# A change to a kernel

A Trainium2 kernel in raw Bass. Each change is traced through the code before it is run; then its result is given, and at the end why.

## The inputs

From the reference program:

~~~python
D_MODEL = 1024
BATCH = 1
SEQ = 256
DEPTH = 2
DEC_BATCH = 8
DEC_SEQ = 4
PAST_LEN = 256
PAGE_SIZE = 128
HEAD_DIM = 64
BLK = 128
ROPE_THETA = 10000.0
LN_EPS = 1e-5
RMS_EPS = 1e-6
TINY = 1e-30
ALPHA = (2 * DEPTH) ** 0.25
BETA = (8 * DEPTH) ** -0.25
N_EVEN = (DEPTH + 1) // 2
N_ODD = DEPTH // 2
HG_HEADS = 8
HG_DK = 64
HG_DV = 64
HG_CHUNK = 64
NSA_HEADS = 8
NSA_KV_HEADS = 2
NSA_GROUP = NSA_HEADS // NSA_KV_HEADS
CMP_BLOCK = 32
SEL_BLOCK = 64
SEL_RATIO = SEL_BLOCK // CMP_BLOCK
SEL_TOPN = 8
SEL_FORCE = 1e4
NSA_WINDOW = 512
EVEN_SPLITS = (HG_HEADS * HG_DK, HG_HEADS * HG_DK, HG_HEADS * HG_DV, HG_HEADS * HG_DV,
               NSA_HEADS * HEAD_DIM, 2 * NSA_KV_HEADS * HEAD_DIM, 2 * NSA_KV_HEADS * HEAD_DIM,
               2 * NSA_KV_HEADS * HEAD_DIM, 3 * NSA_HEADS)
EVEN_IN = sum(EVEN_SPLITS)
EVEN_MIX = HG_HEADS * HG_DV + NSA_HEADS * HEAD_DIM
DIL_HEADS = 16
DIL_CONFIGS = ((128, 1), (512, 4), (2048, 16))
DIL_MAX_WINDOW = 2048
PEER_HEADS = 8
~~~

The reference program's inputs, by name, type and shape:

~~~text
x_prompt: float32 [1, 256, 1024]
x_sample: float32 [8, 4, 1024]
state_hgrn: float32 [1, 8, 8, 64, 64]
cache_cmp_kv: float32 [1, 20, 128, 2, 2, 64]
cache_slc_kv: float32 [1, 20, 128, 2, 2, 64]
cache_win_kv: float32 [1, 8, 256, 2, 2, 64]
cache_dil_kv: float32 [1, 8, 256, 2, 16, 64]
page_table: int32 [8, 2]
hg_gamma: float32 [3, 512]
even_w_in: float32 [1, 1024, 3352]
even_w_out: float32 [1, 1024, 1024]
hg_norm_g: float32 [1, 512]
nsa_cmp_pe: float32 [1, 32, 2, 64]
odd_w_in: float32 [1, 1024, 3072]
odd_w_out: float32 [1, 1024, 1024]
ln_mix_g: float32 [2, 1024]
ln_mix_b: float32 [2, 1024]
peer_w_q: float32 [2, 1024, 2048]
peer_sub_keys: float32 [2, 8, 2, 128, 128]
peer_u: float32 [2, 16384, 1024]
peer_v: float32 [2, 16384, 1024]
ln_ffn_g: float32 [2, 1024]
ln_ffn_b: float32 [2, 1024]
~~~

## The kernel

This version passes the check below. Parts that the changes do not touch are left out, as marked.

~~~python
from contextlib import ExitStack
import numpy as np
import concourse.bass as bass
from concourse import mybir
F32 = mybir.dt.float32
U32 = mybir.dt.uint32
I32 = mybir.dt.int32
ALU = mybir.AluOpType
ACT = mybir.ActivationFunctionType
AX = mybir.AxisListType.X
D = 1024
KC = D // 128
SEQ = 256
DEC_B, DEC_T = 8, 4
NS = DEC_B * DEC_T
PAST = 256
PAGE = 128
NPG = PAST // PAGE
NTOK = SEQ + NS
ROWS = (128, 128, NS)
TILES = len(ROWS)
# ... lines 22 to 27 left out
KV, GR = 2, 4
NBLK = PAST // 32
# ... lines 30 to 32 left out
HP = HEADS // 2
DIL = ((128, 1), (512, 4), (2048, 16))
PH, PK, NK = 8, 16, 128
# ... lines 36 to 38 left out
PAIRS = PK + (PK - 1) * SHORT
RING = 8
GROUP = 2
# ... lines 42 to 44 left out
def shape_constants():
# ... lines 46 to 82 left out
    parts = dict(
# ... lines 84 to 98 left out
class Steps:
    def __init__(self, k, eng, name):
        self.sem, self.eng, self.n = k.sem(name), eng, 0
    def __call__(self, ins):
        self.n += 1
        ins.then_inc(self.sem, 1)
        self.eng.wait_ge(self.sem, self.n)
class Core:
# ... lines 107 to 113 stand in the diff
        self.const = self.sbuf("const", list(CONST.shape))
        self.ps = ctx.enter_context(nc.psum_tensor("ps", [128, 8, 512], F32))
    def sem(self, name, role=None):
        if self.side and role:
            key = (role, self.side_set)
            if key not in self.side_sems:
                self.side_sems[key] = self.nc.alloc_semaphore(f"side{self.side_set}_{role}")
                self.stage_sems.append(self.side_sems[key])
            self.side_taken.append(self.side_sems[key])
            return self.side_sems[key]
# ... lines 124 to 128 left out
        self.n_stored += 1
        sp.dma_start(dst, src).then_inc(self.stored, 16)
    def wait_for_stores(self, sp):
# ... lines 132 to 138 stand in the diff
        self.nc.clear_and_free_semaphores(self.stage_sems)
        self.stage_sems = []
        self.nc.all_engine_barrier()
        self.dve_steps.n = 0
        self.dve_steps.sem = self.sem("dve_steps")
# ... lines 144 to 164 left out
def load_inputs(k, x_prompt, x_sample, const):
    nc = k.nc
    loaded = k.sem("loaded")
    with nc.Block() as block:
        @block.sync
        def _(sp):
            sp.dma_start(k.const[:, :], const).then_inc(loaded, 16)
            sp.dma_start(k.x[:, 0:2, :], x_prompt.rearrange("o (t p) d -> p (o t) d", p=128)).then_inc(loaded, 16)
            sp.dma_start(k.x[0:NS, 2, :], x_sample.rearrange("b t d -> (b t) d")).then_inc(loaded, 16)
# ... lines 174 to 180 stand in the diff
            self.parts[engine] = part
        return keep
    def run(self, name, eng):
        count = 0
        if name in self.parts:
            for _ in self.parts[name](eng):
                count += 1
                yield
            assert count == self.ticks, (count, self.ticks)
        else:
            for _ in range(self.ticks):
                yield
def alone(k, *stages, scalar=None, following=()):
    with k.nc.Block() as block:
        @block.tensor
        def _(pe):
            for stage in stages:
                for _ in stage.run("tensor", pe):
                    pass
        @block.vector
        def _(dve):
            for stage in stages:
                for _ in stage.run("vector", dve):
                    pass
        @block.scalar
        def _(act):
            for stage in scalar or stages:
                for _ in stage.run("scalar", act):
                    pass
        @block.gpsimd
        def _(pool):
            for stage in stages:
                if "gpsimd" in stage.parts:
                    stage.parts["gpsimd"](pool)
        @block.sync
        def _(sp):
            for part in ("early loads", "sync"):
                for stage in stages:
                    if part in stage.parts:
                        stage.parts[part](sp)
            for stage in following:
                stage.parts.pop("early loads")(sp)
ALL_BANKS = tuple(range(8))
SIDE_BANKS = tuple(range(2, 8))
def transposes(k, name, groups, banks=ALL_BANKS, loads=(), early=False):
    nc, nb = k.nc, len(banks)
# ... lines 227 to 234 stand in the diff
        if len(dst.shape) == 3:
            return flat.rearrange("p (a b) -> p a b", b=dst.shape[2])
        return flat
    @stage.on("early loads" if early else "sync")
    def _(sp):
        for dst, src in loads:
            sp.dma_start(dst, src).then_inc(loaded, 16)
    @stage.on("tensor")
    def _(pe):
        if loads:
            pe.wait_ge(loaded, 16 * len(loads))
        for i, (srcs, dst) in enumerate(groups):
# ... lines 247 to 252 left out
            last.then_inc(turned, 1)
            yield
        yield
    def take_out(eng, side):
        done, copy = outs[side]
        yield
        for i in range(len(groups)):
            if i % 2 == side:
                eng.wait_ge(turned, i + 1)
                copy(groups[i][1], out_view(i)).then_inc(done, 1)
# ... lines 263 to 266 left out
def transpose_x(k, name, tiles=(0, 1, 2), banks=ALL_BANKS):
    groups = []
# ... lines 269 to 273 left out
def project_rows(k, name, w, widths, out, wbuf, tiles=(0, 1, 2), banks=ALL_BANKS):
# ... lines 275 to 277 left out
    landed = [k.sem(name, f"w_landed{i}") for i in range(slots)]
    half_done, product, v_out, s_out = [k.sem(name, n) for n in ("half_done", "product", "v_out", "s_out")]
    n_t = len(tiles)
    loads = [(j, half) for j in range(len(widths)) for half in range(2)]
    jobs = [(j, t) for j in range(len(widths)) for t in tiles]
    ticks = []
# ... lines 284 to 289 left out
    stage = Stage(k, len(ticks), 1.0)
    def load(sp, i):
        j, half = loads[i]
        sp.dma_start(wbuf[:, i % slots, :, 0:widths[j]], w_v[:, 4 * half:4 * half + 4, starts[j]:starts[j] + widths[j]])\
          .then_inc(landed[i % slots], 16)
    @stage.on("early loads")
    def _(sp):
        for i in range(slots):
            load(sp, i)
    @stage.on("sync")
    def _(sp):
        for i in range(slots, len(loads)):
            sp.wait_ge(half_done, n_t * (i - slots + 1))
            load(sp, i)
    @stage.on("tensor")
    def _(pe):
        for tick in ticks:
            for what, *rest in tick:
                if what == "multiply":
                    j, half, t, sub = rest
                    i, load = jobs.index((j, t)), 2 * j + half
# ... lines 311 to 333 left out
def project_wide(k, name, w, groups, out, wbuf, t, banks):
# ... lines 335 to 338 left out
    pieces, ticks, jobs, after = [], [], [], []
# ... lines 340 to 350 left out
    for at, base, n_j, done in after:
# ... lines 352 to 354 left out
    stage = Stage(k, len(ticks), 1.0)
    def load(sp, i):
        c0, n_c, at, width = pieces[i]
        sp.dma_start(wbuf[:, i % slots, :].rearrange("p (c n) -> p c n", n=width), w_v[:, c0:c0 + n_c, at:at + width])\
          .then_inc(landed[i % slots], 16)
    @stage.on("early loads")
    def _(sp):
        for i in range(slots):
            load(sp, i)
    @stage.on("sync")
    def _(sp):
        for i in range(slots, len(pieces)):
            sp.wait_ge(piece_done, i - slots + 1)
            load(sp, i)
# ... lines 369 to 386 left out
    def take_out(eng, side, done, copy):
        for tick in ticks:
            for what, *rest in tick:
                if what == "leave" and rest[0] % 2 == side:
                    job, ready = rest
# ... lines 392 to 397 left out
def project_cols(k, name, w, n, outT, wbuf, toks=(slice(0, NTOK),), banks=ALL_BANKS, by=("vector", "scalar")):
# ... lines 399 to 403 left out
    landed = [k.sem(name, f"w_landed{i}") for i in range(slots)]
    product = k.sem(name, "product")
    outs = [k.sem(name, {"vector": "v_out", "scalar": "s_out"}[engine]) for engine in by]
    n_cols, n_by = n // 128, len(by)
    stage = Stage(k, 2 * n_cols + 1, 0.7 + n_tok / 256)
    def load(sp, j):
        sp.dma_start(wbuf[:, j % slots, :, :], w_v[:, :, 256 * j:256 * (j + 1)]).then_inc(landed[j % slots], 16)
    @stage.on("early loads")
    def _(sp):
        for j in range(slots):
            load(sp, j)
    @stage.on("sync")
    def _(sp):
        for j in range(slots, n // 256):
            sp.wait_ge(product, 2 * (j - slots + 1))
            load(sp, j)
    @stage.on("tensor")
    def _(pe):
        for i in range(n_cols):
# ... lines 423 to 425 left out
            if i >= nb:
                pe.wait_ge(outs[(i - nb) % n_by], (i - nb) // n_by + 1)
# ... lines 428 to 438 left out
    def take_out(eng, side, done, copy):
        for _ in range(2):
            yield
        for i in range(n_cols):
            if i % n_by == side:
                eng.wait_ge(product, i + 1)
                for tok, place in zip(toks, places):
                    last = copy(outT[:, i, tok], k.bank(banks[i % nb])[:, place])
                last.then_inc(done, 1)
# ... lines 448 to 451 left out
    for side, engine in enumerate(by):
        stage.on(engine)(lambda eng, side=side, engine=engine: take_out(eng, side, outs[side], copies[engine]))
    return stage
def norm_first(k, z, stats, variance):
# ... lines 456 to 459 left out
    nc.vector.tensor_scalar(stats[:, 14:15], stats[:, 13:14], LN_EPS, None, ALU.add).then_inc(variance, 1)
def norm_second(k, z, stats):
    nc, step = k.nc, k.dve_steps
    step(nc.vector.reciprocal(stats[:, 15:16], stats[:, 15:16]))
    step(nc.vector.tensor_scalar(z, z, stats[:, 12:13], stats[:, 15:16], ALU.subtract, ALU.mult))
def norm_third(k, z, out, gain, bias):
# ... lines 466 to 472 stand in the diff
    n_t, pieces = len(tiles), KC // 2
    per = [len(w_piece(i, w[:, 0])) for i in range(pieces)]
    stage = Stage(k, pieces * n_t * 2 + 3 * n_t, 1.2)
    stage.weights[pieces * n_t * 2:] = [3.5] * (3 * n_t)
    by_tile = slots >= pieces
    order = [(i, n) for n in range(n_t) for i in range(pieces)] if by_tile else [(i, n) for i in range(pieces) for n in range(n_t)]
    def bank(n, h):
        return k.bank(banks[2 * n + h])
    def load(sp, i):
        for dst, src in w_piece(i, w[:, i % slots]):
# ... lines 483 to 488 stand in the diff
    def _(sp):
        sp.dma_start(gb[:, 0, :], gain.partition_broadcast(128)).then_inc(row_landed, 16)
        sp.dma_start(gb[:, 1, :], bias.partition_broadcast(128)).then_inc(row_landed, 16)
        for i in range(slots, pieces):
            sp.wait_ge(used, i - slots + 1)
            load(sp, i)
    @stage.on("tensor")
    def _(pe):
        for i, n in order:
            t = tiles[n]
            if n == 0:
                pe.wait_ge(landed[i % slots], 16 * sum(per[j] for j in range(i % slots, i + 1, slots)))
# ... lines 501 to 508 left out
        for _ in range(3 * n_t):
# ... lines 510 to 512 left out
        for _ in range(pieces * n_t * 2):
# ... lines 514 to 529 left out
    def _(act):
        for _ in range(pieces * n_t * 2):
            yield
        for n, t in enumerate(tiles):
            act.wait_ge(variance, n + 1)
            nc.scalar.activation(stats[0:ROWS[t], 15:16], stats[0:ROWS[t], 14:15], ACT.Sqrt).then_inc(rooted, 1)
            for _ in range(3):
                yield
    return stage
def rotate(k, src, dst, tile_rows, heads, tmp):
# ... lines 540 to 546 left out
    nc.vector.tensor_tensor(a, s[:, :, 0:half], cos, ALU.mult)
    nc.vector.tensor_tensor(b, s[:, :, half:HD], sin, ALU.mult)
    nc.vector.tensor_tensor(c, s[:, :, 0:half], sin, ALU.mult)
# ... lines 550 to 561 stand in the diff
    leaving = [i for i, it in enumerate(items) if it["leave"]]
    ticks = []
    def scores(i):
# ... lines 565 to 574 left out
    for i in range(n_items):
# ... lines 576 to 579 left out
        for r in rounds_of[i]:
            count = len(items[i]["parts"][rounds[r][1]][2])
            for at in range(0, count, 8):
                ticks.append([("values", r, at, min(at + 8, count))])
                if at == 0 and r != rounds_of[i][-1]:
# ... lines 585 to 590 stand in the diff
    def score_bank(i):
        b = pairs[i % 2]
        return k.ps[:, b:b + 2, :].rearrange("p a b -> p (a b)")
# ... lines 594 to 597 left out
    def den(i):
        return small[0:items[i]["rows"], 2, i % 3, 0:items[i]["groups"]]
    def inv(i):
        return small[0:items[i]["rows"], 3, i % 3, 0:items[i]["groups"]]
# ... lines 602 to 607 stand in the diff
                last = nc.tensor.matmul(score_bank(i)[p0:p0 + pn, c0:c0 + cn], lhsT, rhs, start=start, stop=stop)
            if b == len(items[i]["scores"]):
                last.then_inc(scored, 1)
        def turn(r):
            i, j = rounds[r]
            it = items[i]
            pe.wait_ge(ready, i + 1)
            if r >= n_tb:
                pe.wait_ge(copied, r - n_tb + 1)
            k0, kn, _ = it["parts"][j]
            for g in range(it["groups"]):
                last = nc.tensor.transpose(k.bank(turn_banks[r % n_tb])[0:kn, g * 128:g * 128 + it["rows"]],
                                           view(i)[:, g, k0:k0 + kn], k.c("ident")[0:it["rows"], 0:it["rows"]])
            last.then_inc(turned, 1)
        def values(r, a, b):
# ... lines 623 to 628 stand in the diff
                    pe.wait_ge(left, before)
            for out, lhsT, pick, start, stop in mms[a:b]:
                last = nc.tensor.matmul(out, lhsT, pick(probT[0:kn, r % 2, :]), start=start, stop=stop, skip_group_check=True)
            if b == len(mms):
                last.then_inc(summed, 1)
# ... lines 634 to 643 left out
    def _(dve):
        def mask_and_top(i):
            it = items[i]
            g, n, r = it["groups"], it["n"], it["rows"]
            dve.wait_ge(scored, i + 1)
            if i >= 3:
                dve.wait_ge(turned, rounds_of[i - 3][-1] + 1)
# ... lines 651 to 657 left out
            nc.vector.tensor_scalar(low(i), top(i), LEAST, -SCALE, ALU.max, ALU.mult).then_inc(masked, 1)
        def normalise(i):
            it = items[i]
            g, n = it["groups"], it["n"]
            dve.wait_ge(expd, i + 1)
# ... lines 663 to 669 left out
            nc.vector.tensor_tensor(view(i), view(i), bc(inv(i), 2, n), ALU.mult).then_inc(ready, 1)
        for tick in ticks:
            for what, *rest in tick:
# ... lines 673 to 676 left out
                elif what == "leave" and rest[0] in leaving:
                    i = rest[0]
                    dve.wait_ge(summed, rounds_of[i][-1] + 1)
                    for dst, src in items[i]["leave"]:
                        last = nc.vector.tensor_copy(dst, src)
                    last.then_inc(left, 1)
            yield
    @stage.on("scalar")
    def _(act):
        def exps(i):
            act.wait_ge(masked, i + 1)
# ... lines 688 to 691 left out
            last.then_inc(expd, 1)
        def copy(r):
# ... lines 694 to 696 left out
            act.wait_ge(turned, r + 1)
            if r >= 2:
                act.wait_ge(summed, r - 1)
            nc.scalar.copy(probT[0:kn, r % 2, 0:w], k.bank(turn_banks[r % n_tb])[0:kn, 0:w]).then_inc(copied, 1)
        for tick in ticks:
            for what, *rest in tick:
                if what == "exp":
                    exps(*rest)
                elif what == "copy":
# ... lines 706 to 711 stand in the diff
class StateInputs:
    def __init__(self, k, ctx):
        self.masks = k.sbuf("level_masks", [128, len(LEVELS) + 1, 128], U32, ctx)
        self.gamma = k.sbuf("hg_gamma", [12, 128], ctx=ctx)
        self.state = k.sbuf("hg_state", [128, HG // 2, DEC_B, HD], ctx=ctx)
        self.landed, self.loads = k.sem("state_inputs_landed"), 2 + HG // 2
    def load(self, k, sp, gamma, state):
        sp.dma_start(self.gamma[:, :], gamma.rearrange("r (c p) -> (r c) p", p=128)).then_inc(self.landed, 16)
        sp.dma_start(self.masks[:, :, :], k.level_masks).then_inc(self.landed, 16)
        for c in range(HG // 2):
            sp.dma_start(self.state[:, c, :, :], state[0, :, 2 * c:2 * c + 2].rearrange("b h k v -> (h k) b v")).then_inc(self.landed, 16)
def recurrence(k, h, hT, cat, inputs, fin, new, norm_g, state_prompt, state_sample):
# ... lines 724 to 727 left out
    s = {n: k.sem("hg_" + n) for n in (
        "gamma_turned", "bounds_diff", "bounds_exp", "sigmoid", "cross_product", "spread", "state_product", "out_product",
        "state_ready", "squares", "root", "gates")}
    products, factors = [[k.sem(f"hg_{n}_tile{t}") for t in range(TILES)] for n in ("products", "factors")]
    with ExitStack() as ctx:
# ... lines 733 to 740 left out
        q_b = k.sbuf("hg_q_b", [128, C4, DEC_B, NS], ctx=ctx)
        keyT = k.sbuf("hg_keyT", [128, TILES, 512], ctx=ctx)
        v_b = k.sbuf("hg_v_b", [NS, 2, DEC_B, HD], ctx=ctx)
        with nc.Block() as block:
            @block.tensor
            def _(pe):
                pe.wait_ge(inputs.landed, 16 * inputs.loads)
                nc.tensor.transpose(k.bank(0)[:, 0:12], inputs.gamma[:, :], k.c("ident")[0:12, 0:12]).then_inc(s["gamma_turned"], 1)
            @block.scalar
            def _(act):
                nc.scalar.activation(sg[:, :, :], hT[:, :, :], ACT.Sigmoid).then_inc(s["sigmoid"], 1)
                act.wait_ge(s["bounds_diff"], 1)
                nc.scalar.activation(small[:, 16:28], small[:, 16:28], ACT.Exp).then_inc(s["bounds_exp"], 1)
# ... lines 754 to 883 left out
            def _(sp):
                sp.wait_ge(s["state_ready"], 1)
                k.store(sp, state_prompt[0, 0].rearrange("(c e) k v -> (e k) c v", e=2), fin[:, :, :])
                for c in range(C4):
                    dst = state_sample[0, :, 2 * c:2 * c + 2].rearrange("b h k v -> (h k) b v")
                    k.store(sp, dst, new[:, c])
# ... lines 890 to 898 left out
        def _(sp):
            sp.dma_start(g[:, :], norm_g.partition_broadcast(128)).then_inc(row, 16)
        @block.scalar
        def _(act):
            for t, r in enumerate(ROWS):
                nc.scalar.activation(sgate[0:r, t, :], h[0:r, t, G0:G0 + 512], ACT.Sigmoid).then_inc(s["gates"], 1)
            for t, r in enumerate(ROWS):
                act.wait_ge(s["squares"], t + 1)
                nc.scalar.activation(ms[0:r, t, 8:16], ms[0:r, t, 0:8], ACT.Sqrt).then_inc(s["root"], 1)
# ... lines 908 to 934 left out
    def __init__(self, k, ctx):
        self.rows = {n: k.sbuf("cache_" + n, [128, DEC_B, NPG, 256], ctx=ctx) for n in ("cmp", "slc", "win")}
        self.pages = k.sbuf("pages", [128, DEC_B * NPG], I32, ctx)
        self.pages_f = k.sbuf("pages_f", [128, DEC_B * NPG], ctx=ctx)
        self.index = k.sbuf("page_rows", [128, DEC_B * NPG], U32, ctx)
        self.pe = k.sbuf("cmp_pe", [32, 128], ctx=ctx)
        self.pages_in, self.index_ready, self.gathered, self.loaded = [
            k.sem(n) for n in ("pages_in", "page_rows_ready", "pages_gathered", "window_cache_in")]
    def stage(self, k, state_inputs, a):
        stage = Stage(k, 1)
        nc, step = k.nc, k.dve_steps
        @stage.on("early loads")
        def _(sp):
            sp.dma_start(self.pages[:, :], a["page_table"].rearrange("b n -> (b n)").partition_broadcast(128)).then_inc(self.pages_in, 16)
        @stage.on("sync")
        def _(sp):
            state_inputs.load(k, sp, a["hg_gamma"], a["state_hgrn"])
            sp.dma_start(self.pe[:, :], a["nsa_cmp_pe"][0].rearrange("r h d -> r (h d)")).then_inc(self.loaded, 16)
            for b in range(DEC_B):
                sp.dma_start(self.rows["win"][:, b], a["cache_win_kv"][0, b].rearrange("(n p) x h d -> p n (x h d)", p=128))\
                  .then_inc(self.loaded, 16)
        @stage.on("vector")
        def _(dve):
            dve.wait_ge(self.pages_in, 16)
            step(nc.vector.tensor_copy(self.pages_f[:, :], self.pages[:, :]))
            step(nc.vector.tensor_scalar(self.pages_f[:, :], self.pages_f[:, :], float(PAGE), k.c("row"), ALU.mult, ALU.add))
            nc.vector.tensor_copy(self.index[:, :], self.pages_f[:, :]).then_inc(self.index_ready, 1)
            yield
        @stage.on("gpsimd")
        def _(pool):
            pool.wait_ge(self.index_ready, 1)
            for n in ("cmp", "slc"):
                rows = a[f"cache_{n}_kv"][0].rearrange("n p x h d -> (n p) (x h d)")
                for j in range(DEC_B * NPG):
                    nc.gpsimd.indirect_dma_start(out=self.rows[n][:, j // NPG, j % NPG, :], out_offset=None, in_=rows,
                                                 in_offset=bass.IndirectOffsetOnAxis(ap=self.index[:, j:j + 1], axis=0))\
                      .then_inc(self.gathered, 16)
# ... lines 972 to 975 left out
def sparse_attention(k, h, catT, caches, outs):
    nc, step = k.nc, k.dve_steps
    (cmp_p, cmp_s, slc_p, slc_s, win_p, win_s) = outs
    with ExitStack() as outer:
# ... lines 980 to 983 left out
        qT = {n: k.sbuf("q_T" + n, [128, GR, NTOK], ctx=outer) for n in ("nope", "rope")}
        kT = {n: k.sbuf("kT_" + n, [128, NTOK], ctx=outer) for n in ("slc", "win")}
        cache, pe_sb = caches.rows, caches.pe
        kTs = {n: k.sbuf("kTs_" + n, [128, DEC_B, PAST], ctx=outer) for n in ("slc", "win")}
        q_b = {n: k.sbuf("q_b" + n, [128, DEC_B, GR, NS], ctx=outer) for n in ("nope", "rope")}
# ... lines 989 to 995 left out
            def _(sp):
                sp.wait_ge(rotated, 1)
                for at, prompt, sample in ((CMP0, cmp_p, cmp_s), (SLC0, slc_p, slc_s), (WIN0, win_p, win_s)):
                    k.store(sp, prompt[0, 0].rearrange("(t p) x h d -> p t (x h d)", p=128), h[:, 0:2, at:at + 256])
                    k.store(sp, sample[0].rearrange("b t x h d -> (b t) (x h d)"), h[0:NS, 2, at:at + 256])
                caches.wait(sp)
            @block.scalar
            def _(act):
                for t, r in enumerate(ROWS):
                    src = h[0:r, t, Q0:Q0 + 512].rearrange("p (kv g d) -> p g kv d", kv=KV, g=GR)
                    dst = qn[0:r, t, :].rearrange("p (g kv d) -> p g kv d", kv=KV, g=GR)
                    nc.scalar.copy(dst, src).then_inc(regrouped, 1)
                for t, r in enumerate(ROWS):
                    nc.scalar.activation(gates[0:r, t, :], h[0:r, t, GATE0:GATE0 + 24], ACT.Sigmoid).then_inc(gate_done, 1)
# ... lines 1010 to 1022 left out
        groups = []
# ... lines 1024 to 1036 left out
            def _(sp):
                k.wait_for_stores(sp)
# ... lines 1039 to 1051 left out
            def _(dve):
                for n in ("nope", "rope"):
                    for g in range(GR):
                        last = nc.vector.tensor_tensor(q_b[n][:, :, g, :], bc(qT[n][:, g, SMP], 1, DEC_B), k.c("batch_cols"), ALU.mult)
                nc.vector.tensor_copy(q_new[:, :, :], qT["rope"][:, :, SMP])
                dve.wait_ge(pooled, 1)
                nc.vector.tensor_copy(kc[:, :, :], k.bank(0)[:, 0:NBLK * (1 + DEC_B)].rearrange("p (i c) -> p i c", c=NBLK))
                step(nc.vector.tensor_copy(vc[:, :, :].rearrange("p i d -> p (i d)"),
                                           k.ps[0:NBLK, 1:4, :].rearrange("p a b -> p (a b)")[:, 0:128 * (1 + DEC_B)]))
        items = []
        for t in range(2):
            bank = 6 + t
            out = k.bank(bank).rearrange("p (g q) -> p g q", q=128)
            for br, n in ((1, "slc"), (2, "win"), (0, "cmp")):
                for kv in range(KV):
# ... lines 1067 to 1071 left out
                    parts = []
                    for j in range(1 if n == "cmp" else t + 1):
                        val = vc[:, 0, p] if n == "cmp" else h[:, j, base + 64 * kv:base + 64 * kv + 64]
# ... lines 1075 to 1084 left out
        for br, n in ((1, "slc"), (2, "win"), (0, "cmp")):
            for kv in range(KV):
# ... lines 1087 to 1095 left out
                if n == "cmp":
                    parts = [(0, NBLK, [(dst(b), vc[:, 1 + b, p], own(b), False, True) for b in range(DEC_B)])]
                else:
                    scores.append((0, 128, PAST, NS, q_new[p].rearrange("p g t -> p (g t)"), kT[n][p, SMP], True, True))
                    parts = [(PAST, NS, [(out[p, :], h[0:NS, 2, base:base + 64], lambda pT: pT[:, 0:128], n == "slc", False)])]
# ... lines 1101 to 1106 left out
def rotate_and_store(k, name, qk, val, tiles, out_p, out_s, tmp):
    nc = k.nc
    rotated = k.sem(name, "rotated")
    stage = Stage(k, 4 * len(tiles), 2.5)
    @stage.on("vector")
    def _(dve):
        for n, t in enumerate(tiles):
            r = ROWS[t]
            for at in (0, 512, 1024, 1536):
                rotate(k, qk[0:r, n, at:at + 512], qk[0:r, n, at:at + 512], (t, r), HEADS // 2, tmp)
                if at == 1536:
                    nc.vector.memset(k.pad[:, :], 0.0).then_inc(rotated, 1)
                yield
    @stage.on("sync")
    def _(sp):
        for n, t in enumerate(tiles):
            sp.wait_ge(rotated, n + 1)
            dst = out_s[0].rearrange("b t x h d -> (b t) x (h d)") if t == 2 else \
                out_p[0, 0, 128 * t:128 * (t + 1)].rearrange("p x h d -> p x (h d)")
            k.store(sp, dst[:, 0, :], qk[0:ROWS[t], n, D:2 * D])
            k.store(sp, dst[:, 1, :], val[0:ROWS[t], t, :])
        k.wait_for_stores(sp)
    return stage
def dilated_prompt(k, name, t, qT, kT, val, catT, bufs, pairs, turn_banks, out_bank):
    items = []
    nk = 128 * (t + 1)
    for q4 in range(HEADS // 4):
        head = [4 * q4 + g for g in (0, 2, 1, 3)]
        parts = []
# ... lines 1136 to 1140 left out
        items.append(dict(
            rows=128, groups=4, n=nk, apart=SEQ, mask=k.c("dil_mask")[:, t, 0:nk], count=k.c("dil_count")[:, t, 0:nk], gate=None,
            scores=[(0, 128, g * SEQ, nk, qT[64 * (hd % 2):64 * (hd % 2) + 64, hd // 2, cols(t)],
                     kT[64 * (hd % 2):64 * (hd % 2) + 64, hd // 2, NS:NS + nk], True, True) for g, hd in enumerate(head)],
# ... lines 1145 to 1151 stand in the diff
    kv = cached
    loads = [[(kv[:, x, b], cache[0, b, :, x, 4 * q4:4 * q4 + 4].rearrange("(n p) h d -> p n (h d)", p=128)) for b in range(DEC_B)]
             for x in range(2)]
    groups = []
    for c in range(2):
# ... lines 1157 to 1168 stand in the diff
    def _(dve):
        if q4 == 0:
            k.dve_steps(nc.vector.memset(q_b[:, :, :, :, :], 0.0))
# ... lines 1172 to 1179 stand in the diff
    for c in range(2):
        for b in range(DEC_B):
            scores.append((2 * NS * c, 2 * NS, 0, PAST, q_b[:, c, b].rearrange("p e t -> p (e t)"), kTs[:, c, b, :], b == 0, b == DEC_B - 1))
# ... lines 1183 to 1186 left out
        for e, p in enumerate(each):
            scores.append((NS * (2 * c + e), NS, PAST, NS, qT[p, 2 * q4 + c, SMP], kT[p, 2 * q4 + c, SMP], True, True))
        new.append((out[:, c], val[0:NS, 2, 128 * (2 * q4 + c):128 * (2 * q4 + c + 1)],
                    (lambda pT, c=c: pT[:, 2 * NS * c:2 * NS * (c + 1)]), c == 0, False))
# ... lines 1191 to 1197 stand in the diff
def route(k, name, layer, t, qT, keysT, slots, gate, xs, ctx, bank0, routed=None, own=None):
    nc, step = k.nc, k.dve_steps
    HC, r, v = 2 * PH, ROWS[t], k.nc.vector
    s = k.sbuf(name + "_s", [128, HC, NK], ctx=ctx)
    val = k.sbuf(name + "_val", [128, HC, PK], ctx=ctx)
# ... lines 1203 to 1211 left out
    scored, copied, less, expd = [k.sem(name, n) for n in ("scored", "scores_out", "less_top", "expd")]
    flat = s[:, :, :].rearrange("p a n -> p (a n)")
    pairs = flat[:, 0:PH * PAIRS].rearrange("p (h c) -> p h c", c=PAIRS)
    same = flat.rearrange("p (h k j) -> p h k j", k=PK, j=PK)
    by_scalar = routed is not None
    PIECE = 4
    SCORE_TICKS, COPY_TICKS = 4, 2
    weights = [0.3] * SCORE_TICKS + [0.3 if by_scalar else 1.0] * COPY_TICKS + [1.0, 1.0, 0.6] * (HC // PIECE) + [0.8]
# ... lines 1220 to 1223 left out
    stage = Stage(k, TICKS, 1.0)
    stage.weights = weights
# ... lines 1226 to 1229 left out
    def _(pe):
        for i in range(HC):
            last = nc.tensor.matmul(k.bank(bank0 + i // 4)[0:r, 128 * (i % 4):128 * (i % 4 + 1)], qT[:, i, own or cols(t)],
                                    keysT[:, i, :], start=True, stop=True, skip_group_check=True)
            if i % 8 == 7:
                last.then_inc(scored, 1)
            if i % 4 == 3:
                yield
        for _ in range(TICKS - SCORE_TICKS):
            yield
    @stage.on("scalar")
    def _(act):
        for _ in range(SCORE_TICKS):
            yield
        for n in range(COPY_TICKS):
            if by_scalar:
                act.wait_ge(scored, n + 1)
                copy_out(nc.scalar.copy, 2 * n).then_inc(copied, 1)
            yield
        for _ in range(EXP_TICK - SCORE_TICKS - COPY_TICKS):
            yield
        act.wait_ge(less, 1)
        nc.scalar.activation(e[0:r], e[0:r], ACT.Exp).then_inc(expd, 1)
        for _ in range(TICKS - EXP_TICK):
            yield
    @stage.on("vector")
    def _(dve):
        for _ in range(SCORE_TICKS):
            yield
        for n in range(COPY_TICKS):
            if not by_scalar:
                dve.wait_ge(scored, n + 1)
                step(copy_out(v.tensor_copy, 2 * n))
            yield
        def sixteen_best(x, best, where, n, ready=None):
            for i0 in range(0, n, PIECE):
                if ready is not None and i0 % 8 == 0:
                    dve.wait_ge(ready, i0 // 8 + 1)
# ... lines 1268 to 1333 left out
VISITS = ((0, 0), (0, 2), (0, 1), (1, 0), (1, 1), (1, 2))
# ... lines 1335 to 1348 left out
class Experts:
    def __init__(self, k, table, slots, gate, xs, gain, bias, outs, ctx):
        self.k, self.table, self.slots, self.gate, self.xs, self.outs = k, table, slots, gate, xs, outs
        self.gain, self.bias = gain, bias
# ... lines 1353 to 1356 left out
        self.gb = k.sbuf("ffn_gb", [128, 2, D], ctx=ctx)
        self.z = k.sbuf("ffn_z", [128, D], ctx=ctx)
        self.stats = k.sbuf("ffn_stats", [128, 16], ctx=ctx)
# ... lines 1360 to 1365 left out
        self.ticks = self.n + LAG + 3
# ... lines 1367 to 1375 left out
        return sum(1 for i in range(s + 1) if self.by_dve(i) == dve)
# ... lines 1377 to 1379 left out
        return sum(1 for n in range(i + 1) if self.shared(n))
# ... lines 1381 to 1444 left out
    def scalar(self, act):
        k, nc = self.k, self.k.nc
        for s in range(self.ticks):
# ... lines 1448 to 1451 left out
            if s % GROUP == 0 and 0 < s <= self.n:
# ... lines 1453 to 1473 left out
                last.then_inc(self.spread, 1)
            i = next((i for i in range(len(VISITS)) if FIRST[i + 1] - 1 + LAG == s), None)
            if i is not None:
                r = ROWS[VISITS[i][1]]
                act.wait_ge(self.variance, i + 1)
                nc.scalar.activation(self.stats[0:r, 15:16], self.stats[0:r, 14:15], ACT.Sqrt).then_inc(self.rooted, 1)
            yield
    def tensor(self, pe):
        k, nc = self.k, self.k.nc
        for tick in range(self.ticks):
            s = tick - LAG
            if 0 <= s < self.n:
# ... lines 1486 to 1488 left out
                if s % GROUP == 0:
                    pe.wait_ge(self.spread, s // GROUP + 1)
# ... lines 1491 to 1505 left out
    def load_rows(self, sp, layer):
        before = sum(1 for done, _ in VISITS if done < layer)
        if before:
            sp.wait_ge(self.normed, before)
        sp.dma_start(self.gb[:, 0, :], self.gain[layer].partition_broadcast(128)).then_inc(self.rows_in, 16)
        sp.dma_start(self.gb[:, 1, :], self.bias[layer].partition_broadcast(128)).then_inc(self.rows_in, 16)
# ... lines 1512 to 1520 left out
def side_ticks(k, stages, name, eng, ended, base):
    for n, stage in enumerate([Stage(k, 0)] + stages):
        yield from stage.run(name, eng)
# ... lines 1524 to 1529 stand in the diff
    spans = []
    for i in range(len(windows)):
        spans.append((windows[i][0], windows[i + 1][0] if i + 1 < len(windows) else experts.ticks))
    def both(name, eng):
        main = {"tensor": experts.tensor, "vector": experts.vector, "scalar": experts.scalar}[name](eng)
        base = 0
        for (a, b), (_, stages) in zip(spans, windows):
            side = side_ticks(k, stages, name, eng, ended, base) if stages else iter(())
            weights = [0.5] * 2 + [w for st in stages for w in st.weights + [0.5] * 2] if stages else []
            base += len(stages) + 1 if stages else 0
            reached = np.cumsum(weights)
            done = 0
# ... lines 1542 to 1548 left out
        for _ in main:
            raise AssertionError("steps left over")
    with k.nc.Block() as block:
        @block.gpsimd
        def _(pool):
            experts.pool(pool)
        @block.tensor
        def _(pe):
            both("tensor", pe)
        @block.vector
        def _(dve):
            both("vector", dve)
        @block.scalar
        def _(act):
            both("scalar", act)
        @block.sync
        def _(sp):
            experts.load_rows(sp, 0)
            n, layer = 0, 1
            for start, stages in windows:
# ... lines 1569 to 1574 left out
                for stage, following in zip(chain, stages + [None]):
# ... lines 1576 to 1582 left out
                    for sem in stage.sems:
                        sp.sem_clear(sem)
            experts.stores(sp)
def dilated_tile(k, name, t, a, o, val, kT):
    r, tiles = ROWS[t], (t,)
    stages = [transpose_x(k, name + "_x", tiles, SIDE_BANKS)]
    with ExitStack() as outer:
        catT = k.xT
        qT = k.sbuf(name + "_qT", [128, HP, COL0[t] + r], ctx=outer)
        cached = k.sbuf(name + "_cache", [128, 2, DEC_B, NPG, 256], ctx=outer) if t == 2 else None
        with ExitStack() as inner:
# ... lines 1594 to 1604 left out
            groups = [([qk[0:r, 0, at + 128 * (c + j):at + 128 * (c + j + 1)] for j in range(4)], dst[:, c:c + 4, cols(t)])
                      for dst, at in ((qT, 0), (kT, D)) for c in range(0, HP, 4)]
            stages.append(transposes(k, name + "_qk", groups, SIDE_BANKS))
        if t == 2:
            w = cached[:, 0].rearrange("p b n (c z) -> p (b n c) z", z=256).rearrange("p (s c n) z -> p s c (n z)", s=2, c=2)
        else:
# ... lines 1611 to 1620 stand in the diff
                stages.append(dilated_prompt(k, f"{name}_p{t}", t, qT, kT, val, catT, bufs, (2, 4), (6,), 7))
        gb = k.sbuf(name + "_gb", [128, 2, D], ctx=outer)
# ... lines 1623 to 1629 stand in the diff
    r = ROWS[t]
    with ExitStack() as late:
        qT = k.sbuf(name + "_qT", [128, 2 * PH, r], ctx=late)
        keysT = k.sbuf(name + "_keysT", [128, 2 * PH, NK], ctx=late)
        with ExitStack() as load:
# ... lines 1635 to 1637 left out
            stages = [turn_keys(k, name + "_keys", a["peer_sub_keys"][1], keys, keysT, SIDE_BANKS),
# ... lines 1639 to 1669 left out
def build(nc, a, o):
    with ExitStack() as whole:
# ... lines 1672 to 1677 left out
        with ExitStack() as ctx:
# ... lines 1679 to 1691 left out
            with ExitStack() as first:
                qT = k.sbuf("peer_qT", [128, 2 * PH, NTOK], ctx=first)
                keysT = k.sbuf("peer_keysT", [128, 2 * PH, NK], ctx=first)
                wbuf = experts.uv[:, :, :].rearrange("p s (c n) -> p s c n", n=256)
                with ExitStack() as load:
# ... lines 1697 to 1699 left out
                    with ExitStack() as mix:
                        w = k.sbuf("even_w_out", [128, 4, 2, D], ctx=mix)
                        gb, z, stats = experts.gb, experts.z, experts.stats
# ... lines 1703 to 1715 left out
            with ExitStack() as second:
                val = k.sbuf("dil_val", [128, TILES, D], ctx=second)
# ... lines 1718 to 1745 left out
~~~

## The check

Each version is built for the chip and then run in the instruction-level simulator with its race detector on. The run must end, and the outputs must be finite and agree with the reference within bounds. A version can fail by a data race, a semaphore race, a deadlock, NaN or inf, wrong values, a read of memory that it has not written, or a refusal by the build. The simulator fills memory that was never written with NaN and refuses most reads of bytes that still belong to an earlier tile. The race detector takes semaphore waits and drains, with what follows from them, as order. Queue order serves between TensorE's matmuls and transposes, except in the row-tile case below; on another engine it does not order a compute instruction's write after an earlier compute instruction's read, whatever the distance. It also counts as data races, when nothing orders them, two engines on one PSUM bank and 32-partition quadrant, reads included; two matmuls from different row tiles of one tiling mode into one bank and quadrant; and two Pool instructions in which different Q7 cores both read or both write the same 16 partitions, the cores being counted from each operand's start partition. A wait on an engine's compute instruction covers its earlier compute instructions. Most reads of SBUF or PSUM bytes last written under another tensor's name are refused, padding included.

## Change 1, to the kernel above

~~~diff
--- before.py
+++ after.py
@@ -107,7 +107,7 @@
     def __init__(self, nc, ctx):
         self.nc, self.ctx, self.serial, self.stage_sems = nc, ctx, 0, []
         self.stored, self.n_stored = nc.alloc_semaphore("stored"), 0
-        self.side, self.side_set, self.side_sems, self.side_taken = False, 0, {}, []
+        self.side, self.side_set, self.side_sems, self.side_taken, self.hold_side_set = False, 0, {}, [], False
         self.dve_steps = Steps(self, nc.vector, "dve_steps")
         self.x = self.sbuf("x", [128, TILES, D])
         self.xT = self.sbuf("xT", [128, KC, NTOK])
@@ -132,7 +132,7 @@
         sp.wait_ge(self.stored, 16 * self.n_stored)
     def take_side_sems(self):
         taken, self.side_taken = self.side_taken, []
-        if self.side:
+        if self.side and not self.hold_side_set:
             self.side_set = 1 - self.side_set
         return taken
     def fresh_semaphores(self):
@@ -174,7 +174,7 @@
             sp.wait_ge(loaded, 48)
 class Stage:
     def __init__(self, k, ticks, weight=1.0):
-        self.ticks, self.parts, self.sems = ticks, {}, k.take_side_sems()
+        self.ticks, self.parts, self.sems, self.done = ticks, {}, k.take_side_sems(), []
         self.weights = [weight] * ticks
     def on(self, engine):
         def keep(part):
@@ -227,8 +227,10 @@
     turned, v_out, s_out, loaded = [k.sem(name, n) for n in ("turned", "v_out", "s_out", "loaded")]
     ident = k.c("ident")
     stage = Stage(k, len(groups) + 1, 1.5)
+    stage.read = [(turned, len(groups))]
     sizes = [(srcs[0].shape[0], int(np.prod(srcs[0].shape[1:]))) for srcs, _ in groups]
     outs = ((v_out, nc.vector.tensor_copy), (s_out, nc.scalar.copy))
+    stage.done = [(outs[side][0], len(range(side, len(groups), 2))) for side in range(2)]
     def out_view(i):
         (rows, width), (srcs, dst) = sizes[i], groups[i]
         flat = k.bank(banks[i % nb])[0:width, 0:rows * len(srcs)]
@@ -466,7 +468,7 @@
     nc, step = k.nc, k.dve_steps
     step(nc.vector.tensor_tensor(z, z, gain, ALU.mult))
     step(nc.vector.tensor_tensor(out, z, bias, ALU.add))
-def project_out_and_norm(k, name, catT, w_piece, gain, bias, w, gb, z, stats, tiles=(0, 1, 2), banks=ALL_BANKS):
+def project_out_and_norm(k, name, catT, w_piece, gain, bias, w, gb, z, stats, tiles=(0, 1, 2), banks=ALL_BANKS, before_loads=()):
     nc, slots = k.nc, w.shape[1]
     landed = [k.sem(name, f"w_landed{i}") for i in range(slots)]
     row_landed, used, variance, rooted = [k.sem(name, n) for n in ("rows_landed", "w_used", "variance", "rooted")]
@@ -483,6 +485,8 @@
             sp.dma_start(dst, src).then_inc(landed[i % slots], 16)
     @stage.on("early loads")
     def _(sp):
+        for sem, n in before_loads:
+            sp.wait_ge(sem, n)
         for i in range(slots):
             load(sp, i)
     @stage.on("sync")
@@ -550,12 +554,12 @@
     step(nc.vector.tensor_tensor(e, s[:, :, half:HD], cos, ALU.mult))
     nc.vector.tensor_tensor(d[:, :, 0:half], a, b, ALU.subtract)
     step(nc.vector.tensor_tensor(d[:, :, half:HD], c, e, ALU.add))
-def attention(k, name, items, bufs, pairs=(0, 2), turn_banks=(4, 5)):
+def attention(k, name, items, bufs, pairs=(0, 2), turn_banks=(4, 5), before_scores=(), before_values=()):
     nc, step = k.nc, k.dve_steps
     n_items = len(items)
     prob, probT, small = bufs
     scored, masked, expd, ready, turned, copied, summed, left = [
-        k.sem(name, s) for s in ("scored", "masked", "expd", "ready", "turned", "copied", "summed", "left")]
+        k.sem(name, s) for s in ("scored", "masked", "expd", "ready", "prob_turned", "copied", "summed", "left")]
     n_tb = len(turn_banks)
     rounds = [(i, j) for i, it in enumerate(items) for j in range(len(it["parts"]))]
     rounds_of = {i: [r for r, (ii, _) in enumerate(rounds) if ii == i] for i in range(n_items)}
@@ -585,6 +589,7 @@
                     ticks[-1] = [("turn", r + 1), ("copy", r + 1)] + ticks[-1]
         ticks.append([("leave", i)])
     stage = Stage(k, len(ticks), 1.0)
+    stage.read = [(summed, len(rounds))]
     def view(i):
         it = items[i]
         return prob[0:it["rows"], i % 3, 0:it["groups"] * it["n"]].rearrange("p (g n) -> p g n", n=it["n"])
@@ -602,6 +607,9 @@
     @stage.on("tensor")
     def _(pe):
         def scores(i, a, b):
+            if a == 0 and i == 0:
+                for sem, n in before_scores:
+                    pe.wait_ge(sem, n)
             if a == 0 and i >= 2:
                 pe.wait_ge(masked, i - 1)
             for p0, pn, c0, cn, lhsT, rhs, start, stop in items[i]["scores"][a:b]:
@@ -623,6 +631,9 @@
             i, j = rounds[r]
             k0, kn, mms = items[i]["parts"][j]
             if a == 0:
+                if r == 0:
+                    for sem, n in before_values:
+                        pe.wait_ge(sem, n)
                 pe.wait_ge(copied, r + 1)
                 before = sum(1 for n in leaving if n < i)
                 if j == 0 and before:
@@ -706,6 +717,20 @@
                     copy(*rest)
             yield
     return stage
+class Joined(Stage):
+    def __init__(self, stages):
+        self.stages, self.done = stages, stages[-1].done
+        self.ticks = sum(stage.ticks for stage in stages)
+        self.weights = [w for stage in stages for w in stage.weights]
+        self.sems = [sem for stage in stages for sem in stage.sems]
+        self.parts = {}
+        for part in ("early loads", "sync"):
+            having = [stage.parts[part] for stage in stages if part in stage.parts]
+            if having:
+                self.parts[part] = lambda sp, having=having: [load(sp) for load in having]
+    def run(self, name, eng):
+        for stage in self.stages:
+            yield from stage.run(name, eng)
 def attention_buffers(k, name, width, turned, ctx, items=3):
     return (k.sbuf(name + "_prob", [128, items, width], ctx=ctx), k.sbuf(name + "_probT", [128, 2, turned], ctx=ctx),
             k.sbuf(name + "_small", [128, 4, 3, 4], ctx=ctx))
@@ -1145,7 +1170,7 @@
             parts=parts,
             leave=[(catT[:, 2 * q4:2 * q4 + 2, cols(t)], k.bank(out_bank)[:, 0:256].rearrange("p (c q) -> p c q", q=128))]))
     return attention(k, name, items, bufs, pairs, turn_banks)
-def dilated_sample(k, name, q4, cache, qT, kT, val, catT, cached, q_b, ctx, banks, pairs, turn_banks, out_bank):
+def dilated_sample(k, name, q4, cache, qT, kT, val, catT, cached, q_b, before, ctx, banks, pairs, turn_banks, out_bank):
     nc = k.nc
     kTs = k.sbuf(name + "_kTs", [128, 2, DEC_B, PAST], ctx=ctx)
     bufs = attention_buffers(k, name, PAST + NS, 128, ctx, 1)
@@ -1157,12 +1182,21 @@
         for b in range(0, DEC_B, 2):
             groups.append(([kv[:, 0, b + j // NPG, j % NPG, 128 * c:128 * (c + 1)] for j in range(2 * NPG)],
                            kTs[:, c, b:b + 2, :].rearrange("p b s -> p (b s)")))
+    k.hold_side_set = True
     turn_keys = transposes(k, name + "_k", groups, banks, loads[0], True)
-    values_in = k.sem(name, "values_in")
+    values_in, spread_done = k.sem(name, "values_in"), k.sem(name, "queries_spread")
     spread = Stage(k, 1)
     each = [slice(HD * e, HD * (e + 1)) for e in range(2)]
+    load_keys = turn_keys.parts["early loads"]
+    @turn_keys.on("early loads")
+    def _(sp):
+        for sem, n in before.stages[0].read if before else ():
+            sp.wait_ge(sem, n)
+        load_keys(sp)
     @spread.on("early loads")
     def _(sp):
+        for sem, n in before.stages[2].read if before else ():
+            sp.wait_ge(sem, n)
         for dst, src in loads[1]:
             sp.dma_start(dst, src).then_inc(values_in, 16)
     @spread.on("vector")
@@ -1172,8 +1206,7 @@
         for c in range(2):
             for e, p in enumerate(each):
                 last = nc.vector.tensor_tensor(q_b[p, c, :, e, :], bc(qT[p, 2 * q4 + c, SMP], 1, DEC_B), k.c("batch_cols")[p], ALU.mult)
-        k.dve_steps(last)
-        dve.wait_ge(values_in, 16 * DEC_B)
+        last.then_inc(spread_done, 1)
         yield
     scores, new, old = [], [], [[] for _ in range(NPG)]
     out = k.bank(out_bank)[:, 0:4 * NS].rearrange("p (c e t) -> p c e t", c=2, e=2)
@@ -1191,7 +1224,9 @@
     parts = [(PAST, NS, new)] + [(128 * j, 128, old[j]) for j in range(NPG)]
     item = dict(rows=128, groups=1, n=PAST + NS, mask=k.c("new_mask"), count=k.c("new_count"), gate=None, scores=scores, parts=parts,
                 leave=[(catT[p, 2 * q4:2 * q4 + 2, SMP], out[p, :, e, :]) for e, p in enumerate(each)])
-    return [turn_keys, spread, attention(k, name, [item], bufs, pairs, turn_banks)]
+    k.hold_side_set = False
+    return [Joined([turn_keys, spread, attention(k, name, [item], bufs, pairs, turn_banks, turn_keys.done + [(spread_done, 1)],
+                                                 [(values_in, 16 * DEC_B)])])]
 def turn_keys(k, name, sub_keys, keys, keysT, banks):
     return transposes(k, name, [([keys[:, 4 * i + j, :] for j in range(4)], keysT[:, 4 * i:4 * i + 4, :]) for i in range(4)],
                       banks, [(keys[:, :, :], sub_keys.rearrange("h c k d -> k (h c) d"))], True)
@@ -1524,6 +1559,7 @@
         eng.drain().then_inc(ended, 1)
         yield
         eng.wait_ge(ended, 4 * (base + n + 1))
+        eng.drain()
         yield
 def experts_and_side_work(k, experts, windows):
     ended = k.sem("side_stage_ended")
@@ -1611,10 +1647,12 @@
             w = k.sbuf(name + "_w_out", [128, 3, 2, D], ctx=outer)
         if t == 2:
             q_b = k.sbuf(name + "_q_b", [128, 2, DEC_B, 2, NS], ctx=outer)
+            before = None
             for q4 in range(HEADS // 4):
                 with ExitStack() as inner:
-                    stages += dilated_sample(k, f"{name}_s{q4}", q4, a["cache_dil_kv"], qT, kT, val, catT, cached, q_b, inner, SIDE_BANKS,
+                    stages += dilated_sample(k, f"{name}_s{q4}", q4, a["cache_dil_kv"], qT, kT, val, catT, cached, q_b, before, inner, SIDE_BANKS,
                                              (2, 4), (6,), 7)
+                    before = stages[-1]
         else:
             with ExitStack() as inner:
                 bufs = attention_buffers(k, f"{name}_p{t}", 512 * (t + 1), 512, inner)
@@ -1623,7 +1661,8 @@
         z, stats = k.sbuf(name + "_z", [128, D], ctx=outer), k.sbuf(name + "_stats", [128, 16], ctx=outer)
         w_v = a["odd_w_out"][0].rearrange("(c p) n -> p c n", p=128)
         stages.append(project_out_and_norm(k, name + "_out", catT, lambda i, dst: [(dst, w_v[:, 2 * i:2 * i + 2, :])], a["ln_mix_g"][1],
-                                           a["ln_mix_b"][1], w, gb, z, stats, tiles, SIDE_BANKS))
+                                           a["ln_mix_b"][1], w, gb, z, stats, tiles, SIDE_BANKS,
+                                           before.stages[0].read if t == 2 else ()))
     stages.append(transpose_x(k, name + "_y", tiles, SIDE_BANKS))
     return stages
 def late_routing(k, name, t, a, route_tile):
~~~

### Trace

1. The diff, in order.
 - `Core.__init__` gains `hold_side_set`; `take_side_sems` flips `side_set` only when it is false.
 - `Stage` gains `done = []`.
 - `transposes` records `read = [(turned, len(groups))]` and `done`, the counts of `v_out` and `s_out`.
 - `project_out_and_norm` waits on `before_loads` before its early loads.
 - `attention` gets `before_scores` and `before_values`, renames the role `turned` to `prob_turned`, and records `read = [(summed, len(rounds))]`.
 - `Joined` concatenates ticks, weights, sems and SP parts.
 - `dilated_sample` holds one semaphore set, makes early loads wait on the previous tile's reads, replaces the DVE waits by `spread_done`, and returns one `Joined`.
 - `side_ticks` adds `eng.drain()`.
 - `dilated_tile` passes `before` along.

2. Semaphore names. Three stages now share one set, and `sem` is keyed by `(role, side_set)`. Could two roles coincide? Transposes: turned, v_out, s_out, loaded. Spread: values_in, queries_spread. Attention: scored, masked, expd, ready, prob_turned, copied, summed, left. All fourteen differ; the rename removes the only clash.

3. Set alternation. With the hold true, the first two `Stage` constructors take their sems without a flip. `k.hold_side_set = False` precedes `attention(...)`, whose sems are made in the same set and whose `Stage` then flips. So tile q4 and tile q4+1 use opposite sets. `Joined.__init__` does not call `Stage.__init__`, so there is no extra flip. Twelve flips became four, both even, so the parity of later stages is kept.

4. Python details. `outs` is defined before `stage.done` reads it. The second `@turn_keys.on("early loads")` replaces the part, while `load_keys` keeps the old one. `Joined` is built after both replacements, so it captures the guarded versions. Neither transposes with `early=True` nor attention has a `"sync"` part, so only early loads exist. `stages[0].read` and `stages[2].read` are set by transposes and attention. `before` is read only where `t == 2`.

5. kTs into scores. The barrier between key turning and attention is gone. There are 2 * 4 = 8 groups; side 0 has 4 and side 1 has 4, one increment each by `copy(...).then_inc(done, 1)`. PE waits v_out 4 and s_out 4 at `a == 0 and i == 0`, and there is one item. Each wait covers that engine's earlier copies, so all of kTs is written.

6. PSUM. Turning uses banks 2 to 7 (group 5 in bank 7, groups 6 and 7 back in 2 and 3). Attention writes scores to the pair at 2, turned probabilities to 6 and values to 7. Could a PE write meet a copy still reading? The waits of step 5 mean all eight copies have finished before the first score matmul, and later PE writes follow it on the same queue. DVE reads scores only after `scored`. No bank conflict remains here.

7. q_b. Formerly `k.dve_steps(last)` waited; now `last.then_inc(spread_done, 1)`. PE waits for 1, and the last tensor_tensor covers the three before it. For q4 = 0, the memset still goes through `k.dve_steps`, so the overwrite is ordered. For q4 = 1, the write follows tile 0's PE reads across the `ended` wait, with a drain before it. DVE's next attention work waits for `scored`, which itself follows `spread_done`.

8. Values. The removed `dve.wait_ge(values_in, 16 * DEC_B)` reappears on PE at `r == 0`, before the value matmuls. `loads[1]` has 8 DMAs, 128 in all, the full sum, so no partial completion can meet it. Round 0 uses `new`; rounds 1 and 2 use the cached values and stand later on PE.

9. Refill of the cache half that holds keys. During tile q4, SP issues the next tile's early loads. It waits `turned` 8 of tile q4; each group's last transpose increments once, and MATMULs complete in program order as the Trainium skill's TensorE page states. All reads of `kv[:, 0]` are then over. The landing goes to `loaded` of the other set, which PE awaits in the next tile.

10. Refill of the value half. SP waits `summed` at `len(rounds)`: parts are one new plus two old, so 3, and each round increments when `b == len(mms)`. The third increment follows all reads of `kv[:, 1]`. Could SP waiting here deadlock? Tile q4 needs only its own loads, which were issued one stage earlier, and keys are issued before values in `Joined`. PE therefore reaches `summed` 3 without these DMAs. No cycle appears.

11. First tile. `before` is None, so keys and values are both loaded during the query/key transposes stage; values come one stage earlier than before. `cached` is an outer allocation, and the transposes read `qk`, not `cached`. Whether an earlier projection borrows it stands in lines left out; rotation already separates such a stage from this point.

12. Output projection. For t == 2, `w` views `cached[:, 0]`, the keys half, two slots. Its early loads now run during tile 3 and wait that tile's `turned` 8. The row loads into `gb` stay in "sync", so they do not move into tile 3, where inner buffers could share those bytes.

13. Clears. SP waits on `turned` and `summed` of the running stage and clears `stage.sems` later on its own queue; the concatenated list includes all fourteen. PE's new waits come before its drain and `ended` increment. The exact SP lines between are left out, but `ended` counts to 4 per stage, one more than the three generators give, so SP evidently takes part. Values and key DMAs have been awaited in full before any clear.

14. Ticks and the drain. `Joined.run` yields the sum of the three tick counts, matching its weights; `spread` yields once on vector. `eng.drain()` after the `ended` wait sits before the same `yield`, so no tick is added. A drain waits only for its own engine's issued work, none of which depends on a later instruction there.

15. Weighing. The riskiest new accesses are the refills of the two cache halves while the tile still runs, and the score matmuls without a barrier. The first are closed by `sp.wait_ge(sem, n)` on `turned` 8 and `summed` 3, the second by `before_scores`. No fault follows from the printed lines; a pass is expected, with the remaining doubt in the unseen SP sequencing.

Verdict before the run: it passes the check (chance of passing: 84 in 100).

### Result

The version passed the check. It also gave the right result on a Trainium2 chip.

## Why change 1 passed

A near version failed with a data race:

~~~text
RaceCondition: Single-core race (core 0)
WRITE(sample_cache_292) without proper synchronization with prior op WRITE(sample_cache_292) that updates side1_loaded to 16, but this WRITE only waited on side1_loaded >= 0 since its last clear or decrement (144 increments before that are not counted). Both are SDMA packets (numbered per (queue, engine) ring, over the whole run, in the order their producers registered them): prior is packets on HWDGE queue of SP (qSPDynamicHW) engines 0,1,2,3,4,5,6,7,8,9,10,11,12,13,14,15 (#194 on engine 0); current is packets on HWDGE queue of SP (qSPDynamicHW) engines 0,1,2,3,4,5,6,7,8,9,10,11,12,13,14,15 ( [cut]
[cut]
~~~

From that version to this one:

~~~diff
--- before.py
+++ after.py
@@ -469,5 +469,5 @@
     step(nc.vector.tensor_tensor(z, z, gain, ALU.mult))
     step(nc.vector.tensor_tensor(out, z, bias, ALU.add))
-def project_out_and_norm(k, name, catT, w_piece, gain, bias, w, gb, z, stats, tiles=(0, 1, 2), banks=ALL_BANKS):
+def project_out_and_norm(k, name, catT, w_piece, gain, bias, w, gb, z, stats, tiles=(0, 1, 2), banks=ALL_BANKS, before_loads=()):
     nc, slots = k.nc, w.shape[1]
     landed = [k.sem(name, f"w_landed{i}") for i in range(slots)]
@@ -486,4 +486,6 @@
     @stage.on("early loads")
     def _(sp):
+        for sem, n in before_loads:
+            sp.wait_ge(sem, n)
         for i in range(slots):
             load(sp, i)
@@ -1660,5 +1662,6 @@
         w_v = a["odd_w_out"][0].rearrange("(c p) n -> p c n", p=128)
         stages.append(project_out_and_norm(k, name + "_out", catT, lambda i, dst: [(dst, w_v[:, 2 * i:2 * i + 2, :])], a["ln_mix_g"][1],
-                                           a["ln_mix_b"][1], w, gb, z, stats, tiles, SIDE_BANKS))
+                                           a["ln_mix_b"][1], w, gb, z, stats, tiles, SIDE_BANKS,
+                                           before.stages[0].read if t == 2 else ()))
     stages.append(transpose_x(k, name + "_y", tiles, SIDE_BANKS))
     return stages
~~~

The easiest place to break is the keys half of `cached`. Joining the three stages removes the stage boundaries between the key transposes and the next tile's early loads, so SP can issue loads while the running tile still uses that half. For the next sample tile, `before.stages[0].read` holds the key load until `turned` reaches 8. The output projection's `w` is a view of `cached[:, 0]` as well, and its early loads run beside the last tile. There the added `before_loads` wait, fed by `before.stages[0].read if t == 2 else ()`, does the same work. `turned` 8 implies that PE passed `pe.wait_ge(loaded, 16 * len(loads))`, 128, so the key load has landed and been read.

The near version lacks exactly this wait. Its message reports a write of the sample cache against a prior write that raises `side1_loaded` to 16, the current write having waited only for 0. The prior write is a key load of a sample tile (`loaded` serves `loads[0]`); the message is cut before it says more of the current one, but it is the projection's early weight load: the next sample tile's key load waits for `turned` 8 in the near version too, and the added wait stands directly before the projection's early loads. Both go through the SP queue, and the Trainium skill's DMA page states that the queue does not order two DMAs; the completion semaphore does. The two versions differ only in this wait.

The trace in hindsight. The forecast was right. Step 12 decided it: it found that `w` views the keys half and that its loads wait for `turned` 8; step 9 covers the same half between sample tiles and step 10 the values half. Step 9, on which step 12 rests, argued from finished reads; the near version's message shows the landing of the earlier key load is also at stake, which the same wait covers through PE's wait for `loaded` 128. Step 11 rested on left-out lines about who borrows `cached` earlier, and step 13 guessed from the count of 4 that SP takes part in `ended`; the pass shows that neither hid a fault the checker finds, though it does not prove the guess, and the correct chip run shows no harm there.

To carry over. When stages are merged so that loads are issued while the previous stage still runs, list every later load into the reused buffer, including one through a view under another name, and check that each waits for a semaphore that implies both the earlier load's landing and its last read.
